# A change to a kernel

A Trainium2 kernel in raw Bass. Each change is traced through the code before it is run; then its result is given, and at the end why.

## The inputs

From the reference program:

~~~python
D_MODEL = 2048
BATCH = 1
SEQ = 256
DEPTH = 1
N_MIXERS = 4
GROUP_WIDTH = D_MODEL // N_MIXERS
N_HEADS_GLA = 4
N_HEADS_GDN = 4
N_POOL_GROUPS = 4
N_HEADS_FOX = 4
HEAD_DIM = GROUP_WIDTH // 4
GLA_KEY_DIM = HEAD_DIM // 2
GLA_GATE_RANK = 16
GLA_GATE_TAU = 16.0
GDN_CONV = 4
POOL_WINDOWS = (2, 4, 8, 16)
POOL_GROUP_DIM = GROUP_WIDTH // N_POOL_GROUPS
CHUNK = 64
FOX_BLOCK = 128
D_FF = 256 * int(math.ceil(8 * D_MODEL / 3 / 256))
FFN_CONV = 3
EPS = 1e-6
IN_SPLITS = (
    N_HEADS_GLA * GLA_KEY_DIM,
    N_HEADS_GLA * GLA_KEY_DIM,
    GROUP_WIDTH,
    GROUP_WIDTH,
    GLA_GATE_RANK,
    3 * GROUP_WIDTH,
    GROUP_WIDTH,
    N_HEADS_GDN,
    N_HEADS_GDN,
    GROUP_WIDTH,
    GROUP_WIDTH,
    GROUP_WIDTH,
    GROUP_WIDTH,
    N_HEADS_FOX,
)
IN_WIDTH = sum(IN_SPLITS)
SPLIT_IDX = tuple(sum(IN_SPLITS[:i + 1]) for i in range(len(IN_SPLITS) - 1))
HEAD_DIM_2 = 64
NSA_HEADS = 16
NSA_KV_HEADS = 2
NSA_HPG = NSA_HEADS // NSA_KV_HEADS
NEG = -1e30
def setup_inputs(seed=0):
    out = dict(first_inputs(seed))
    for name, value in second_inputs(seed + 1).items():
        if name != "x":
            out[name + "_2"] = value
    return out
def setup_inputs(seed=0):
    import zlib
    import numpy as np
    out = dict(_drawn_inputs(seed))
    spreads = {}
    factors = {'gla_w_lr': 3.4,
     'gla_b_lr': 8.0,
     'gla_norm': 4.491,
     'gdn_a_log': 6.163,
     'gdn_norm': 5.134,
     'pool_scale': 3.726,
     'fox_f_bias': 116.848,
     'ffn_conv_b': 8.0,
     'attn_norm_2': 7.218,
     'cmp_pos_k_2': 8.0,
     'sinks_2': 38.136,
     'ffn_norm_2': 41.7,
     'final_norm_2': 22.082,
     'cmp_pos_v_2': 8.0}
    for name, (base, spread) in spreads.items():
        noise = np.random.default_rng([zlib.crc32(name.encode()), seed]).standard_normal(out[name].shape)
        drawn = base * np.exp(spread * noise) if base else spread * noise
        out[name] = jnp.asarray(drawn.astype(out[name].dtype))
    for name, factor in factors.items():
        out[name] = (out[name] * factor).astype(out[name].dtype)
    return out
~~~

## The kernel

This version passes the check below. Parts that the changes do not touch are left out, as marked.

~~~python
from contextlib import ExitStack
import concourse.bass as bass
import numpy as np
from concourse import mybir
ALU = mybir.AluOpType
ACT = mybir.ActivationFunctionType
F32 = mybir.dt.float32
I32 = mybir.dt.int32
U32 = mybir.dt.uint32
X_AXIS = mybir.AxisListType.X
P = 128
T = 256
NT = T // P
# ... lines 14 to 20 left out
CH = 64
SUB = 16
SUBS = CH // SUB
# ... lines 24 to 28 left out
GLA_Q, GLA_K, GLA_V, GLA_G, GLA_LR = 0, 256, 512, 1024, 1536
GDN_QKV, GDN_G, GDN_B, GDN_A = 1552, 3088, 3600, 3604
POOL_U, FOX_Q, FOX_K, FOX_V, FOX_F, W1 = 3608, 4120, 4632, 5144, 5656, 5660
# ... lines 32 to 45 left out
VEC = {
    "norm_mix": (0, 0, 16), "norm_ffn": (0, 16, 16), "attn_norm": (0, 32, 16), "ffn_norm2": (0, 48, 16),
    "gdn_conv": (0, 64, 48), "gla_b": (0, 112, 2), "gla_norm": (0, 114, 1), "gdn_norm": (0, 115, 1), "pool_scale": (0, 116, 4),
# ... lines 49 to 54 left out
def tables():
    i = np.arange(P)
    same = (i[:, None] // CH) == (i[None, :] // CH)
# ... lines 58 to 69 left out
    row, col = i[:, None] % CH, np.arange(CH)[None, :]
    cols["gla_mask"] = (row <= col) & (row // SUB == col // SUB)
    spread = np.zeros((P, P + SUB))
    spread[:CH, SUB - 1:CH:SUB] = 1
    spread[CH:, CH + SUB - 1:P:SUB] = 1
# ... lines 75 to 78 left out
    reset[:, ::CH] = 0
# ... lines 80 to 95 left out
    at, off = {}, 0
    for name, c in cols.items():
        at[name] = (off, c.shape[1])
        off += c.shape[1]
    return at, np.concatenate([np.asarray(c, np.float32) for c in cols.values()], axis=1)
TAB_AT, TAB = tables()
# ... lines 102 to 110 stand in the diff
    "start_pe": (("bias_rows_ps", 1), ("vec_T", 1), ("mod_sum", 6), ("gate_sum", 4)),
    "late_loads": (("cmp_w_in", 16 * 6), ("wq_in", 0)),
    "start_act": (("cond", 1), ("vcols", 2), ("gate_out", 4), ("down_p1", 2), ("out2_p1", 2)),
    "seven_vec": (("down_sums", 1 + 4 * 44 + 14), ("out2_sums", 0)),
# ... lines 115 to 121 stand in the diff
    def __init__(self, eng, at, own):
        self.eng, self.at, self.own, self.n, self.turn = eng, at, own, {}, None
    def __call__(self, ins, name=None, wait=True):
        name = name or self.own
        ins.then_inc(self.at(name, 0)[0], 1)
        self.n[name] = self.n.get(name, 0) + 1
# ... lines 128 to 131 left out
        self.per, self.turn, self.before = per, i, dict(self.n)
# ... lines 133 to 138 left out
def build(nc, a, out, scratch, shifted):
    ctx = ExitStack()
    sb = lambda n, s, d=F32: ctx.enter_context(nc.sbuf_tensor(n, s, d))
    sems = {}
    def sem(name):
        name = STEP_OF[name][0] if name in STEP_OF else name
        if name not in sems:
            sems[name] = ctx.enter_context(nc.semaphore(name))
        return sems[name]
    def at(name, n):
        return sem(name), n + STEP_OF[name][1] if name in STEP_OF else n
    tab = sb("tab", [P, TAB.shape[1]])
# ... lines 151 to 155 left out
    vc = lambda name, k=0, n=1: vcols[:, VEC[name][0], VEC[name][1] + k:VEC[name][1] + k + n]
# ... lines 157 to 163 left out
    proj = sb("proj", [P, NT, W1])
# ... lines 165 to 169 left out
    flat_proj = proj[:].rearrange("p t n -> p (t n)")
    def carve(base, sizes):
        views, off = {}, 0
        for name, shape in sizes.items():
            n = int(np.prod(shape))
            v = base[:, off:off + n]
            if len(shape) == 2:
                v = v.rearrange("p (a b) -> p a b", b=shape[1])
            elif len(shape) == 3:
                v = v.rearrange("p (a b c) -> p a b c", b=shape[1], c=shape[2])
            views[name] = v
            off += n
        assert off <= base.shape[1], (off, base.shape)
# ... lines 183 to 192 left out
    mod |= carve(flat_proj[:, 3128:], {"late": (4, 2, MB)})
# ... lines 194 to 196 left out
    pair_buf = lambda n: (gla["pair"][:, 0], flat_hT[:, 0:1024], gla["pair"][:, 1], flat_hT[:, 1024:2048])[n]
    pair_view = lambda n: pair_buf(n).rearrange("p (s b t) -> p s b t", s=8, b=T // SUB)
    key_blocks = lambda t, i: proj[:, t, POOL_U + 512 * i:POOL_U + 512 * (i + 1)].rearrange("p (c m) -> p c m", c=4)
    far_scratch = proj[:, :, POOL_U + 1536:POOL_U + 1920]
    far_k = lambda i: far_scratch[:, :, 32 * i * (i - 1):32 * i * (i + 1)].rearrange("p g (c s) -> p g c s", c=4)
    far_q = proj[:, :, GLA_Q:GLA_Q + 192].rearrange("p g (c b t) -> p g c b t", c=4, b=SUBS - 1)
    gate_pairs = gates[:].rearrange("p g (q b n) -> p (g q) b n", b=2, n=NB)
    w_lr = pool["w_lr"][0:16, 0, :]
# ... lines 205 to 210 stand in the diff
    TURNS += [(GDN_QKV + 256 * j, P, 2, "vec") for j in range(6)] + [(GDN_G, P, 2, "act"), (GDN_G + 256, P, 2, "act")]
    FOX_T, POOL_T, GLA_T, GDN_T = 0, 4, 6, 11
    turn_bank = lambda g: g % 4 if g < GDN_T else 4 + g % 2
    def turn_taken(g):
        who = TURNS[g][3]
        return sem("turn_" + who), sum(t[3] == who for t in TURNS[:g + 1])
    gdn = carve(arena[:], {
        "in": (12, 260), "conv": (12, T), "gate": (4, T), "sq": (8, T), "beta": (1, 8), "z": (1, 8), "e": (1, 8), "l": (1, 8), "u1": (1, 8),
# ... lines 219 to 238 left out
    def s_blocks(lo, hi):
        first, home = [h for h in S_HOME if h[0] <= lo][-1]
        assert NB * (hi - first) <= home.shape[1]
# ... lines 242 to 280 left out
    in2_cols = lambda pos: slice(NB * IN2[pos], min(NB * IN2[pos] + NB, W2))
# ... lines 282 to 322 left out
    def _(sp):
# ... lines 324 to 387 left out
        for half in range(2):
# ... lines 389 to 445 left out
        for t in range(NT):
            for half in range(2):
                cols = slice(D // 2 * half, D // 2 * (half + 1))
# ... lines 449 to 452 left out
    def _(pool_eng):
        def mod_load(cols, j):
            pool_eng.dma_start(mod["ring"][:, j % 4], w_mod[:, 2 * j:2 * j + 2, cols]).then_inc(sem(f"mod_slot{j % 4}"), 16)
        for j in range(4):
            mod_load(slice(0, MB), j)
        pool_eng.memset(gates[:], 0.0).then_inc(sem("gates_zero"), 1)
        for j in range(4, MOD_UNITS):
            pool_eng.wait_ge(*at("mod_used", j - 3))
            mod_load(slice(0, MB), j)
        def mod_turn(i, paced):
            for j in range(MOD_UNITS):
                pool_eng.wait_ge(*at("mod_used", i * MOD_UNITS + (j - 3)))
                if paced:
                    pool_eng.wait_ge(*at("unit_used", i * 5 + (5 * j // MOD_UNITS - 8)))
                pool_eng.sem_inc(sem("pool_turn"), 1)
                mod_load(bass.ds(i * MB, MB), j)
        with pool_eng.Fori(1, SLOTS) as i:
            mod_turn(i, False)
        with pool_eng.Fori(SLOTS, 10) as i:
            mod_turn(i, True)
        plink = Chain(pool_eng, at, "pool_chain")
        pool_eng.wait_ge(*at("unit_used", SLOTS * BLK["out1"]))
        pu, pw, pw2 = pool["u"], pool["w"], pool["w2"]
        N = T + 16
        for buf in (pu, pw, pw2):
            ins = pool_eng.memset(buf[:, :, 0:16], 0.0)
            plink(ins, "pool_zero")
        g0, n0 = turn_taken(POOL_T + 1)
        pool_eng.wait_ge(g0, n0)
        plink(pool_eng.tensor_tensor(pw[:, :, 1:N], pu[:, :, 1:N], pu[:, :, 0:N - 1], ALU.add))
        plink(pool_eng.tensor_tensor(pw2[:, 1:4, 2:N], pw[:, 1:4, 2:N], pw[:, 1:4, 0:N - 2], ALU.add))
        plink(pool_eng.tensor_tensor(pw[:, 2:4, 4:N], pw2[:, 2:4, 4:N], pw2[:, 2:4, 0:N - 4], ALU.add))
        plink(pool_eng.tensor_tensor(pw2[:, 3:4, 8:N], pw[:, 3:4, 8:N], pw[:, 3:4, 0:N - 8], ALU.add))
        inv = tb("pool_inv").rearrange("p (g n) -> p g n", n=16)
        for g, win in enumerate(WINS):
            src = (pw, pw2)[g % 2]
            plink(pool_eng.tensor_tensor(src[:, g, 16:32], src[:, g, 16:32], inv[:, g, :], ALU.mult))
# ... lines 490 to 496 stand in the diff
                if n or j >= 4:
                    pool_eng.wait_ge(*at("mod_used", MOD_EARLY + n * MOD_UNITS + j - 3))
                pool_eng.dma_start(mod["late"][:, j % 4], w_mod[:, 2 * j:2 * j + 2, (10 + n) * MB:(11 + n) * MB]).then_inc(sem(f"mod_slot{j % 4}"), 16)
        def q_in(i, past):
            for k, col in enumerate((QA, QB)):
                ins = pool_eng.tensor_copy(hyb["q_in"][:, k], p2[:, :, bass.ds(i * P + (col + P * past), P)])
            ins.then_inc(sem("q_in"), 1)
        def scaled(i, past, u):
            t, br = UNITS[u]
            n = {"cmp": (7, 15)[t]}.get(br, P * (t + 1))
            pool_eng.wait_ge(*at("att_fac", at_unit(i, past, u + 1)))
            p = hyb["p"][:, u % 4, :, 0:n]
            pool_eng.tensor_tensor(p, p, hst["sum"][:, u, :].unsqueeze(2).to_broadcast([P, 2, n]), ALU.mult).then_inc(sem("att_p"), 1)
        def head_pair(i, past, more=True):
            for u in range(NU):
                scaled(i, past, u)
                if u == 0 and more:
                    pool_eng.wait_ge(*(at("att_turned", at_unit(i, past, -3)) if past else at("q_turned", 1)))
                    q_in(i, past + 1)
        pool_eng.wait_ge(*at("evac_act", EVB["in2"] + 2 + 5))
        pool_eng.wait_ge(*at("evac_vec", EVB["in2"] + 2 + 5))
        q_in(0, 0)
        head_pair(0, 0)
        with pool_eng.Fori(0, 6) as i:
            head_pair(i, 1)
        head_pair(0, 7, False)
        def gather(table, g, r, n):
            pool_eng.wait_ge(*at(f"free{n % ROWS}", n // ROWS + 1))
            pool_eng.indirect_dma_start(row_slots[n % ROWS], None, table, bass.IndirectOffsetOnAxis(expert[:, 0, TOP * g + r:TOP * g + r + 1], 0))\
                    .then_inc(sem(f"row{n % ROWS}"), 16)
        pool_eng.wait_ge(*at("experts", 1))
        for r in range(TOP):
            gather(a["peer_u_2"], 0, r, U_ROW(0, r))
        for g in range(GS):
            if g + 1 < GS:
                pool_eng.wait_ge(*at("experts", g + 2))
# ... lines 533 to 537 left out
    def _(act):
        link = Chain(act, at, "act_chain")
        act.wait_ge(*at("eps_in", 1))
        act.wait_ge(*at("c_in", 16))
        act.activation(c_col[:], c_col[:], ACT.Silu).then_inc(sem("cond"), 1)
# ... lines 543 to 566 left out
        def evac(blk, n, dst, tail, tiles=1, col0=0, scale=None):
            def one(turn, cols, b, w):
                act.wait_ge(*at("unit_used", turn + SLOTS * (blk + b + 1)))
                pair = 2 * (b % 2)
                if scale is None:
                    ins = act.copy(dst[:, 0:tiles, cols], ps[:, pair:pair + tiles, 0:w])
                else:
                    ins = act.activation(dst[:, 0, cols], ps[:, pair, 0:w], ACT.Copy, scale=scale)
# ... lines 575 to 578 left out
            if n % 2:
                one(0, slice((n - 1) * NB + col0, n * NB + col0), n - 1, NB)
            if tail:
                one(0, slice(n * NB + col0, n * NB + col0 + tail), n, tail)
# ... lines 583 to 596 left out
        for b in range(SLOTS):
            act.wait_ge(*at("unit_used", SLOTS * (SLOTS - 1) + b + 1))
            act.copy(proj[:, :, FIRST * b:FIRST * (b + 1)], ps[:, 2 * b:2 * b + 2, 0:FIRST]).then_inc(sem("evac_act"), 1)
        evac(BLK["in1"] + SLOTS, 7, proj, W1 - SLOTS * FIRST - 7 * NB, tiles=2, col0=SLOTS * FIRST)
# ... lines 601 to 625 left out
        for g in range(4):
            act.wait_ge(*at("pool_y", 1))
            act.activation(yT[:, 8 + g, :], ps[:, 5 + g // 2, T * (g % 2):T * (g % 2 + 1)], ACT.Copy, scale=vc("pool_scale", g))\
               .then_inc(sem("pool_out"), 1)
        act.wait_ge(*at("fox_out", 4))
        act.wait_ge(*at("fox_pT_out", 4))
        act_turn(act.activation(gla["q"], taken(GLA_T).rearrange("p (h t) -> p h t", h=2), ACT.Copy, scale=DK ** -0.5))
        for j in range(2):
            act_turn(act.copy(gla["gate"][:, 2 * j:2 * j + 2, :], taken(GLA_T + 2 + j).rearrange("p (h t) -> p h t", h=2)))
        log1p_exp(1, gla["e"], gla["e"])
        act.wait_ge(*at("gla_b", 1))
        act.activation(gla["z"], gla["b"], ACT.Exp).then_inc(sem("gla_eb"), 1)
        act.wait_ge(*at("gla_kd", 1))
        act.activation(gla["e"], gla["e"], ACT.Exp).then_inc(sem("gla_ekd"), 1)
        act.wait_ge(*at("far_diff", 1))
# ... lines 641 to 647 stand in the diff
                    act.wait_ge(*at("ke_turned", b + 1))
                    act.copy(gla["ke_tok"][0:CH, 4 * b:4 * b + 4, :], ps[0:CH, 5 + b, :].rearrange("p (n d) -> p n d", d=P)).then_inc(sem("ke_tok"), 1)
        act_table(SILU_TABLE)
        act.wait_ge(*turn_taken(GLA_T + 3))
        act.activation(gla["gate"], gla["gate"], ACT.Silu).then_inc(sem("gla_gate"), 1)
        act_table(EXP_AND_LOG)
# ... lines 654 to 660 left out
        head_norm(0, gla["pair"].rearrange("p a b -> p (a b)")[:, 0:1024])
        act.wait_ge(*at("mix_out", 2))
        gsm = lambda name: gdn[name][:, 0, :]
        by_tile = lambda v: v.rearrange("p (t h) -> p t h", t=NT)
        link(act.activation(gdn["decay"][:, 0, :], small[:, 8:12], ACT.Exp), "gdn_alog")
        log1p_exp(2, gdn["e"], gdn["l"])
        for j in range(2):
# ... lines 668 to 682 stand in the diff
        act_table(EXP_AND_LOG)
        act.wait_ge(*at("qk_sum", 1))
        link(act.activation(gdn["sq"].rearrange("p n t -> p (n t)"), ps[:, 4:8, :].rearrange("p a b -> p (a b)"), ACT.Ln, bias=stat[:, 30:31]), "qk_ln")
        act.activation(gdn["sq"], gdn["sq"], ACT.Exp, scale=-0.5).then_inc(sem("qk_root"), 1)
        act.wait_ge(*at("gdn_cum_out", 1))
        act.activation(gdn["ecum"], gdn["cum"], ACT.Exp).then_inc(sem("gdn_ecum"), 1)
# ... lines 689 to 692 left out
        for c2 in range(2):
            r = slice(CH * c2, CH * (c2 + 1))
# ... lines 695 to 708 left out
        for lv in range(1, len(LEVELS)):
            for j in range(2):
                act.wait_ge(*at("inv_x", 2 * lv - 1 + j))
                act.copy(flat("X")[:, NB * j:NB * (j + 1)], ps[:, 4 + j, :]).then_inc(sem("inv_x_out"), 1)
# ... lines 713 to 742 left out
        def conv_group(i):
# ... lines 744 to 750 left out
            act.activation(ffn["gate"], ffn["gate"], ACT.Silu).then_inc(sem("gate_silu"), 1)
# ... lines 752 to 758 left out
        for half in range(2):
# ... lines 760 to 817 left out
        def attended(i, past, k, u):
            act.wait_ge(*at("att_pv", at_unit(i, past, u + 2)))
            act.copy(yT[:, bass.ds(i + (past + 8 * k), 1), :], ps[:, 6 + k, 0:T].unsqueeze(1)).then_inc(sem("att_out"), 1)
# ... lines 821 to 835 left out
        for half in range(2):
# ... lines 837 to 853 left out
        def take_head(h):
# ... lines 855 to 858 left out
            pair = 4 + 2 * (h % 2)
            act.copy(peer["q"][:, h % 2], ps[:, pair:pair + 2, 0:T]).then_inc(sem("wq_out"), 1)
# ... lines 861 to 890 left out
    def _(pe):
# ... lines 892 to 974 left out
        def turn(g, banks=4):
            col, w, tiles, _ = TURNS[g]
            if g >= 4:
                pe.wait_ge(*turn_taken(g - banks))
# ... lines 979 to 997 left out
        for g in range(FOX_T, POOL_T):
            pe.wait_ge(*turn_taken(g))
# ... lines 1000 to 1026 left out
        pe.wait_ge(*at("pool_delta", 4))
# ... lines 1028 to 1034 left out
        for g in range(GLA_T, GDN_T):
            turn(g)
        pe.wait_ge(*turn_taken(GLA_T + 4))
        pe.wait_ge(*at("mixer_w_in", 32))
        pe.wait_ge(*at("fox_out", 4))
        for g in range(2):
            ins = pe.matmul(ps[:, 4, T * g:T * (g + 1)], w_lr[:, P * g:P * (g + 1)], gla["lr"][0:16, 0, :], start=True, stop=True)
# ... lines 1042 to 1064 left out
        for c in range(4):
            for g in range(2):
                ins = pe.transpose(ps[0:CH, 5 + c // 2, P * (2 * (c % 2) + g):P * (2 * (c % 2) + g + 1)], gla["ke"][:, g, CH * c:CH * (c + 1)], ident)
            if c % 2:
                ins.then_inc(sem("ke_turned"), 1)
        pe.wait_ge(*at("pool_out", 4))
        pe.wait_ge(*turn_taken(GLA_T + 2))
        pe.wait_ge(*turn_taken(GLA_T + 3))
# ... lines 1073 to 1076 left out
        pe.wait_ge(*at("far_in", 1))
        for g in range(2):
            for c in range(4):
                for i in range(1, SUBS):
                    ins = pe.matmul(ps[:, 7, T * g + CH * c + SUB * i:T * g + CH * c + SUB * (i + 1)], key_blocks(g, i - 1)[:, c, :], far_q[:, g, c, i - 1, :],
                                    start=True, stop=True, skip_group_check=True)
        ins.then_inc(sem("far_att"), 1)
        out1_ahead("decays", 2)
        for n in range(4):
# ... lines 1086 to 1092 stand in the diff
            ins.then_inc(sem("pair_used"), 1)
        pe.wait_ge(*at("gla_att", 2))
        pe.wait_ge(*at("gla_v_in", 16 * 8))
        pe.wait_ge(*at("fox_out", 4))
        for c in range(4):
            for h in range(4):
                g, r = h // 2, slice(CH * (h % 2), CH * (h % 2) + CH)
                dst = ps[:, 6 + h % 2, T * g + CH * c:T * g + CH * (c + 1)]
                ins = pe.matmul(dst, gla["v"][r, c, P * h:P * (h + 1)], gla["att"][r, g, CH * c:CH * (c + 1)],
                                start=True, stop=(c == 0), skip_group_check=True)
                if c > 0:
                    if h == 0:
                        pe.wait_ge(*at("gla_state", c))
                    ins = pe.matmul(dst, gla["state"][r, g, :], gla["qe"][r, g, CH * c:CH * (c + 1)],
                                    start=False, stop=True, skip_group_check=True)
            if c < 3:
                for g in range(2):
                    ins2 = pe.matmul(ps[:, 4, T * g:T * (g + 1)], gla["ke_tok"][0:CH, 2 * c + g, :], gla["v"][0:CH, c, T * g:T * (g + 1)],
# ... lines 1111 to 1120 left out
        head_norm(0, gla["pair"].rearrange("p a b -> p (a b)")[:, 0:1024])
        out1_ahead("decays", 6)
        pe.wait_ge(*at("o_ln", 1))
        for g in range(GDN_T, len(TURNS)):
            if g == GDN_T + 2:
# ... lines 1126 to 1128 left out
        tok = lambda n: slice(P * (n // 4), P * (n // 4 + 1))
# ... lines 1130 to 1132 left out
        for g in range(len(TURNS) - 4, len(TURNS)):
            pe.wait_ge(*turn_taken(g))
# ... lines 1135 to 1140 left out
        pe.wait_ge(*at("qk_sq", 1))
# ... lines 1142 to 1145 left out
        for g in (len(TURNS) - 4, len(TURNS) - 3, len(TURNS) - 2, len(TURNS) - 1):
            pe.wait_ge(*turn_taken(g))
# ... lines 1148 to 1150 left out
        pe.wait_ge(*at("gdn_beta", 1))
        pe.wait_ge(*at("qk_ln", 1))
        for i, name in enumerate(("cum", "beta")):
            for n in range(8):
                ins = pe.transpose(ps[:, 2 + 2 * i + n // 4, P * (n % 4):P * (n % 4 + 1)], gsm(name)[:, n:n + 1].to_broadcast([P, P]), ident)
# ... lines 1156 to 1159 left out
        for n in range(8):
            h, t = n % 4, tok(n)
            pe.matmul(ps[:, 4 + n // 4, P * h:P * (h + 1)], gdn["conv"][:, 4 + h, t], gdn["kb"][:, h, t], start=True, stop=True)
            ins = pe.matmul(ps[:, 6 + n // 4, P * h:P * (h + 1)], gdn["conv"][:, 4 + h, t], gdn["conv"][:, h, t], start=True, stop=True)
# ... lines 1164 to 1175 left out
        for lv in range(1, len(LEVELS)):
# ... lines 1177 to 1182 left out
            pe.wait_ge(*at("inv_off", lv))
            for j in range(2):
# ... lines 1185 to 1188 left out
                ins.then_inc(sem("inv_x"), 1)
            for j in range(2):
                pe.wait_ge(*at("inv_x_out", 2 * lv - 1 + j))
# ... lines 1192 to 1196 left out
                ins.then_inc(sem("inv_delta"), 1)
# ... lines 1198 to 1571 left out
    def _(vec):
        link = Chain(vec, at, "vec_chain")
# ... lines 1574 to 1634 left out
        two = lambda v: v.rearrange("p (g k) -> p g k", g=2)
        for q in range(SLOTS):
# ... lines 1637 to 1643 left out
            if q == 0:
# ... lines 1645 to 1647 left out
                link(vec.scalar_tensor_tensor(out=bias_rows, in0=ps[0:32, 6, 0:384], scalar=-1.0, in1=tb("bias_neg")[0:32, :], op0=ALU.mult, op1=ALU.subtract), "bias_rows")
            mod_finish(q + 1, two(mod_col[:, 0:32])[:, :, ks], two(ps[:, 7, FIRST + 8 * q:FIRST + 8 * q + 8]), two(vc("b_mod1", 0, 32))[:, :, ks], vc("norm_mix", KS * q, KS))
# ... lines 1650 to 1664 left out
        link(vec.tensor_tensor(z2, proj[:, :, FOX_F:FOX_F + 4], small[:, 0:4].unsqueeze(1).to_broadcast([P, NT, 4]), ALU.add))
        link(vec.scalar_tensor_tensor(out=fox["e"], in0=fox["z"], scalar=-1.0, in1=fox["z"], op0=ALU.mult, op1=ALU.max), "abs_z")
# ... lines 1667 to 1672 left out
        link(vec.scalar_tensor_tensor(out=fox["z"], in0=fox["z"], scalar=0.0, in1=fox["l"], op0=ALU.min, op1=ALU.subtract), "fox_lf")
# ... lines 1674 to 1676 left out
        neg2 = tb("neg_tri").unsqueeze(1).to_broadcast([P, 2, P])
        for b in range(2):
            rows = ps[:, 5 + b, :].rearrange("p (h t k) -> p h t k", h=2, t=2)
            hh = slice(2 * b, 2 * b + 2)
# ... lines 1681 to 1683 left out
        for h in range(4):
            bank = (4, 7)[h % 2]
            vec.wait_ge(*at("fox_score", h + 1))
            for t in range(NT):
                r = slice((0, P)[t], (P, 3 * P)[t])
                ins = vec.scalar_tensor_tensor(out=fox["logit"][:, h, r], in0=ps[:, bank, r], scalar=fox["cum"][:, 0, 4 * t + h:4 * t + h + 1],
                                               in1=fox["decay"][:, h, r], op0=ALU.add, op1=ALU.subtract)
# ... lines 1691 to 1697 left out
        for t in range(NT):
            r = slice((0, P)[t], (P, 3 * P)[t])
            rec = fox["rec"][:, 0, 4 * t:4 * t + 4].unsqueeze(2).to_broadcast([P, 4, P * (t + 1)])
            link(vec.tensor_tensor(fox["logit"][:, :, r], fox["logit"][:, :, r], rec, ALU.mult), "fox_p")
        vec.wait_ge(*at("mod_sum", SLOTS + 1))
        link(vec.tensor_tensor(mod_col[:, 32:32 + KT], ps[:, 3, 0:KT], vc("b_mod2", 0, KT), ALU.add), "mod_cols")
# ... lines 1704 to 1706 left out
        gv = lambda name: gla[name].rearrange("p a b -> p (a b)")
        vec.wait_ge(*at("fox_pT_out", 4))
        vec_turn(vec.tensor_copy(gla["k"], taken(GLA_T + 1).rearrange("p (h t) -> p h t", h=2)))
        vec_turn(vec.tensor_copy(gla["lr"][0:16, 0, :], taken(GLA_T + 4)[0:16, 0:T]), True)
        vec.wait_ge(*at("gla_z", 1))
        for g in range(2):
            ins = vec.tensor_scalar(gla["z"][:, g, :], ps[:, 4, T * g:T * (g + 1)], vc("gla_b", g), None, ALU.add)
        link(ins, "gla_z_out")
        link(vec.scalar_tensor_tensor(out=gla["e"], in0=gla["z"], scalar=-1.0, in1=gla["z"], op0=ALU.mult, op1=ALU.max), "abs_z")
        vec.wait_ge(*at("ln_z", 2))
        link(vec.scalar_tensor_tensor(out=gla["z"], in0=gla["z"], scalar=0.0, in1=gla["e"], op0=ALU.min, op1=ALU.subtract))
        for g in range(2):
            ins = vec.tensor_tensor_scan(gla["b"][:, g, :], tb("scan_reset"), gla["z"][:, g, :], 0.0, ALU.mult, ALU.add)
        link(ins)
# ... lines 1721 to 1743 stand in the diff
            near = d[:, :, :, 0:8]
            vec.tensor_scalar(near, near, 0.0, None, ALU.min).then_inc(sem("pair_diff"), 1)
        vec.wait_ge(*at("pool_out", 4))
        pair_diff(0)
        vec.wait_ge(*at("mod_sum", SLOTS + 2))
        scale2 = mod_col[:, 32 + KT:64]
        link(vec.tensor_tensor(scale2, ps[:, 7, 0:KT], vc("b_mod2", KT, KT), ALU.add))
        link(vec.scalar_tensor_tensor(out=scale2, in0=scale2, scalar=1.0, in1=vc("norm_ffn", 0, KT), op0=ALU.add, op1=ALU.mult), "mod_cols")
        vec.wait_ge(*at("gla_eb", 1))
        vec.wait_ge(turn_taken(GLA_T)[0], turn_taken(GLA_T)[1])
        link(vec.tensor_tensor(gla["qe"], gla["q"], gla["z"], ALU.mult))
# ... lines 1755 to 1778 stand in the diff
            vec.wait_ge(*at("pair_used", 2 * g + 2))
            near, far = ps[:, 4 + g, 0:T].rearrange("p (c t) -> p c t", c=4), ps[:, 7, T * g:T * (g + 1)].rearrange("p (c t) -> p c t", c=4)
            att = gla["att"][:, g, :].rearrange("p (c t) -> p c t", c=4)
            link(vec.tensor_tensor(att, near, mask, ALU.mult))
            link(vec.tensor_tensor(att[:, :, SUB:CH], att[:, :, SUB:CH], far[:, :, SUB:CH], ALU.add), "gla_att")
        for c in range(3):
            vec.wait_ge(*at("gla_dstate", c + 1))
            for h in range(4):
                g, r = h // 2, slice(CH * (h % 2), CH * (h % 2) + CH)
                st, ds = gla["state"][r, g, :], ps[r, 4, T * g + P * (h % 2):T * g + P * (h % 2 + 1)]
                if c == 0:
                    ins = vec.tensor_copy(st, ds)
                else:
                    last = CH * c + CH - 1
                    ins = vec.scalar_tensor_tensor(out=st, in0=st, scalar=gla["z"][r, g, last:last + 1], in1=ds, op0=ALU.mult, op1=ALU.add)
            link(ins, "gla_state")
        def head_norm(m, sq, gate, norm, y0):
            vec.wait_ge(*at("o_root", m + 1))
            for j in range(2):
                y, two = yT[:, y0 + j:y0 + j + 3:2, :], lambda v: v.rearrange("p (h t) -> p h t", h=2)
                link(vec.scalar_tensor_tensor(out=y, in0=two(ps[:, 6 + j, :]), scalar=vc(norm), in1=two(sq[:, NB * j:NB * (j + 1)]), op0=ALU.mult, op1=ALU.mult))
                link(vec.tensor_tensor(y, y, gate[:, j:j + 3:2, :], ALU.mult), "mix_out")
        vec.wait_ge(*at("gla_gate", 1))
        head_norm(0, gla["pair"].rearrange("p a b -> p (a b)")[:, 0:1024], gla["gate"], "gla_norm", 0)
# ... lines 1803 to 1807 left out
        link(vec.tensor_tensor(by_tile(gsm("z")), proj[:, :, GDN_A:GDN_A + 4], small[:, 4:8].unsqueeze(1).to_broadcast([P, NT, 4]), ALU.add))
        link(vec.scalar_tensor_tensor(out=gdn["e"], in0=gdn["z"], scalar=-1.0, in1=gdn["z"], op0=ALU.mult, op1=ALU.max), "abs_z")
        for j in range(6):
            vec_turn(vec.tensor_copy(gdn["in"][:, 2 * j:2 * j + 2, 4:T + 4], taken(GDN_T + j).rearrange("p (h t) -> p h t", h=2)), j == 5)
# ... lines 1812 to 1814 left out
        link(vec.tensor_tensor(gdn["g"], gdn["e"], gdn["g"], ALU.subtract))
        link(vec.reciprocal(gdn["u1"], gdn["u1"]))
        link(vec.tensor_tensor(gdn["g"], gdn["g"], gdn["u1"], ALU.mult))
        link(vec.tensor_tensor(gdn["g"], gdn["g"], gdn["l"], ALU.add))
        link(vec.scalar_tensor_tensor(out=gdn["z"], in0=gdn["z"], scalar=0.0, in1=gdn["g"], op0=ALU.max, op1=ALU.add))
        vec.wait_ge(*at("gdn_alog", 1))
        link(vec.scalar_tensor_tensor(out=by_tile(gsm("g")), in0=by_tile(gsm("z")), scalar=-1.0,
# ... lines 1822 to 1828 stand in the diff
        def out1_part(i, units, bank, name):
            vec.wait_ge(*at("unit_used", SLOTS * BLK["out1"] + units))
            r = slice(NB * i, NB * (i + 1))
            for t in range(NT):
                ins = vec.tensor_tensor(part_y[:, t, :], ps[:, bank + t, :], gates[:, 0, r], ALU.mult)
            link(ins, name)
            link(vec.tensor_tensor(x[:, :, r], x[:, :, r], part_y, ALU.add))
# ... lines 1836 to 1840 left out
        vec.wait_ge(*at("qk_root", 1))
        q4, k4 = gdn["conv"][:, 0:4, :], gdn["conv"][:, 4:8, :]
        link(vec.scalar_tensor_tensor(out=q4, in0=q4, scalar=HD ** -0.5, in1=gdn["sq"][:, 0:4, :], op0=ALU.mult, op1=ALU.mult), "qk_norm")
        link(vec.tensor_tensor(k4, k4, gdn["sq"][:, 4:8, :], ALU.mult), "qk_norm")
        vec.wait_ge(*at("gdn_rows", 1))
        vec.wait_ge(*at("turn_act", turn_taken(len(TURNS) - 1)[1]))
# ... lines 1847 to 1849 left out
        for t in range(2):
            link(vec.tensor_tensor(gdn["kb"][:, :, P * t:P * (t + 1)], gdn["conv"][:, 4:8, P * t:P * (t + 1)],
                                   ps[:, 4 + t, :].rearrange("p (h t) -> p h t", h=4), ALU.mult), "kb_out")
        for n in range(8):
            ins = vec.tensor_scalar(gdn["dT"][:, n, :], gdn["rows"][:, n, :], gsm("cum")[:, n:n + 1], 0.0, ALU.subtract, ALU.min)
        for c2 in range(2):
            r = slice(CH * c2, CH * (c2 + 1))
            ins = vec.tensor_tensor(gdn["fac"][r, c2, :], gdn["rows"][r, :, CH * c2 + CH - 1], gsm("cum")[r, :], ALU.subtract)
        link(ins, "gdn_diff")
        vec.wait_ge(*at("gdn_ecum", 1))
        link(vec.tensor_tensor(gdn["u1"], gdn["beta"], gdn["ecum"], ALU.mult), "gdn_bg")
        vec.wait_ge(*at("gdn_dT", 1))
        wide = lambda name: tb(name).unsqueeze(1).to_broadcast([P, 8, P])
        link(vec.tensor_tensor(gdn["dT"], gdn["dT"], wide("tri_chunk"), ALU.mult))
        vec.wait_ge(*at("gdn_kk", 1))
        for j in range(2):
            r = slice(NB * j, NB * (j + 1))
# ... lines 1867 to 1871 left out
        link(vec.tensor_tensor(gdn["invT"], wide("ident"), gdn["off"], ALU.subtract), "invT_out")
# ... lines 1873 to 1877 left out
        for t in range(2):
            r = slice(P * t, P * (t + 1))
            link(vec.tensor_tensor(gdn["conv"][:, 0:4, r], gdn["conv"][:, 0:4, r], gdn["erows"][:, 4 * t:4 * t + 4, :], ALU.mult), "q_decayed")
        link(vec.tensor_tensor(gdn["off"], gdn["LT"], wide(f"level{LEVELS[1]}"), ALU.mult), "inv_off")
        for lv in range(1, len(LEVELS)):
            last = lv == len(LEVELS) - 1
            if not last:
                vec.wait_ge(*at("inv_x", 2 * lv))
                link(vec.tensor_tensor(gdn["off"], gdn["LT"], wide(f"level{LEVELS[lv + 1]}"), ALU.mult), "inv_off")
            for j in range(2):
                r = slice(NB * j, NB * (j + 1))
                vec.wait_ge(*at("inv_delta", 2 * lv - 1 + j))
                ins = vec.tensor_tensor(flat("invT")[:, r], flat("invT")[:, r], ps[:, j, :], ALU.subtract)
                if not last:
                    ins = vec.tensor_tensor(flat("inv")[:, r], flat("inv")[:, r], ps[:, 6 + j, :], ALU.subtract)
# ... lines 1893 to 1932 left out
        def weight_sums(q):
# ... lines 1934 to 1941 left out
            link(vec.tensor_tensor(w["S4"], a12, w["S2"], ALU.subtract), "w_sums", wait=False)
        def token_sums(q):
# ... lines 1944 to 1947 left out
            link(vec.tensor_tensor(to("T1"), h(0, 1), h(0, 0), ALU.subtract), "h_sums", wait=False)
            link(vec.tensor_tensor(to("T3"), h(1, 1), h(0, 1), ALU.subtract), "h_sums")
            link(vec.tensor_tensor(to("T2"), h(1, 1), to("T1"), ALU.subtract), "h_sums")
            link(vec.tensor_tensor(to("T4"), to("T2"), h(1, 0), ALU.subtract), "h_sums", wait=False)
# ... lines 1952 to 2020 left out
        def four_sums(b, t, name):
            link(vec.tensor_tensor(t[:, 0, :], b[:, 1, :], b[:, 0, :], ALU.subtract), name, wait=False)
            link(vec.tensor_tensor(t[:, 2, :], b[:, 3, :], b[:, 1, :], ALU.subtract), name)
            link(vec.tensor_tensor(t[:, 1, :], b[:, 3, :], t[:, 0, :], ALU.subtract), name)
            link(vec.tensor_tensor(t[:, 3, :], t[:, 1, :], b[:, 2, :], ALU.subtract), name, wait=False)
# ... lines 2026 to 2043 left out
        def gated(half, n):
            t = n % 2
            pair = corner[:, 1 + 2 * t:3 + 2 * t, :]
# ... lines 2047 to 2080 left out
        def twice(kinds, blocks):
            vec.wait_ge(*at("evac_act", EVB["in2"] + 2 + blocks))
# ... lines 2083 to 2183 left out
        def out2_part_sum(half, to, left, name, op=ALU.add):
# ... lines 2185 to 2339 left out
def kernel(**inputs):
# ... lines 2341 to 2344 left out
    for name, value in inputs.items():
        v = np.ascontiguousarray(value)
        shape = [n for n in v.shape if n != 1]
        if name in VECTORS:
            shape = [int(np.prod(v.shape))]
# ... lines 2350 to 2362 left out
~~~

## The check

Each version is built for the chip and then run in the instruction-level simulator with its race detector on. The run must end, and the outputs must be finite and agree with the reference within bounds. A version can fail by a data race, a semaphore race, a deadlock, NaN or inf, wrong values, a read of memory that it has not written, or a refusal by the build. The simulator fills memory that was never written with NaN and refuses most reads of bytes that still belong to an earlier tile.

## Change 1, to the kernel above

~~~diff
--- before.py
+++ after.py
@@ -102,9 +102,10 @@
 STEPS = {
     "fox_vec": (("fox_lf", 1), ("fox_cum_out", 1), ("fox_logit", 4), ("fox_max", 1), ("fox_p", 2), ("w_sums", 0)),
     "gla_vec": (("gla_z_out", 1), ("gla_b", 1), ("gla_kd", 1), ("gla_ke", 1), ("gate_conv", 0)),
+    "pool_own": (("pool_delta", 4), ("far_zero", 1), ("last_diff", 1), ("far_in", 1), ("last_pair_q", 1), ("conv_v_sum", 1)),
     "gla_act": (("gla_eb", 1), ("gla_ekd", 1), ("gla_gate", 1), ("up_p1", 0)),
     "gdn_pe": (("qk_sum", 1), ("gdn_cum", 1), ("gdn_rows", 1), ("gdn_kk", 1), ("k_turned", 1), ("v_turned", 1), ("inv_turned", 1)),
-    "gdn_act": (("gdn_alog", 1), ("conv0", 1), ("conv_silu", 1), ("qk_sq", 1), ("gdn_gate", 1), ("gdn_beta", 1), ("qk_ln", 1), ("qk_root", 1), ("gdn_ecum", 1),
+    "gdn_act": (("gdn_alog", 1), ("conv0", 1), ("conv_silu", 1), ("qk_sq", 1), ("conv_v", 1), ("gdn_gate", 1), ("gdn_beta", 1), ("qk_ln", 1), ("qk_root", 1), ("gdn_ecum", 1),
                 ("gdn_erows", 1), ("gdn_dT", 1), ("gdn_fac", 1), ("k_scaled", 1), ("inv_out", 1)),
     "gdn_vec": (("gdn_g", 1), ("conv_sum", 1), ("out1_part0", 1), ("gdn_cum_out", 1), ("out1_part1", 1), ("qk_norm", 2), ("gdn_rows_out", 1), ("kb_out", 2),
                 ("gdn_diff", 1), ("gdn_bg", 1), ("attn_out", 1), ("h_sums", 16), ("act_out", 0)),
@@ -115,7 +116,7 @@
 }
 STEPS |= {f"load{s}": ((f"mod_slot{s}", 12 * 2 * 16), (f"row{s}", 0)) for s in range(4)}
 STEPS |= {f"reuse{s}": ((name, n), (f"free{s}", 0)) for s, (name, n) in enumerate((
-    ("pair_diff", 4), ("pair_exp", 4), ("pair_q", 4), ("pair_used", 4), ("inv_off", 5), ("inv_x", 10), ("inv_x_out", 10), ("inv_delta", 10)))}
+    ("pair_diff", 3), ("pair_exp", 4), ("pair_q", 3), ("pair_used", 4), ("inv_off", 5), ("inv_x", 10), ("inv_x_out", 10), ("inv_delta", 10)))}
 STEPS |= {"reuse8": (("inv_new", 10), ("weights", 0))}
 STEP_OF = {name: (shared, sum(n for _, n in steps[:j])) for shared, steps in STEPS.items() for j, (name, _) in enumerate(steps)}
 class Chain:
@@ -205,6 +206,16 @@
     gla = carve(arena[:], {
         "q": (2, T), "k": (2, T), "gate": (4, T), "lr": (1, T), "z": (2, T), "e": (2, T), "b": (2, T), "pair": (2, 2048),
         "v": (4, 512), "att": (2, T), "qe": (2, T), "ke": (2, T), "ke_tok": (8, P), "state": (2, P)})
+    def pair(n):
+        g, half = n // 2, n % 2
+        blocks = lambda v: gla[v][:, g, :].rearrange("p (b t) -> p b t", t=SUB)
+        w = SUB - 8 * half
+        shape = [P, 8, T // SUB, w]
+        late = lambda v: blocks(v)[:, :, 8 * half:SUB].unsqueeze(1).to_broadcast(shape)
+        early = lambda v: blocks(v)[:, :, 8 * half:8 * half + 8].rearrange("p b s -> p s b").unsqueeze(3).to_broadcast(shape)
+        return pair_view(n), late, early
+    by_block = lambda v: v.rearrange("p g (c b t) -> p g c b t", c=4, b=SUBS)
+    by_chunk = lambda v: v.rearrange("p g (c t) -> p g c t", c=4)
     TURNS = [(FOX_Q, P, 2, "act"), (FOX_Q + 256, P, 2, "act"), (FOX_K, P, 2, "vec"), (FOX_K + 256, P, 2, "vec"),
              (POOL_U, P, 2, "vec"), (POOL_U + 256, P, 2, "vec"),
              (GLA_Q, P, 2, "act"), (GLA_K, P, 2, "vec"), (GLA_G, P, 2, "act"), (GLA_G + 256, P, 2, "act"), (GLA_LR, 16, 1, "vec")]
@@ -490,7 +501,35 @@
             plink(pool_eng.tensor_scalar(src[:, g, 32:N], src[:, g, 32:N], 1.0 / win, None, ALU.mult))
             plink(pool_eng.tensor_tensor(src[:, g, 16:N], src[:, g, 16:N], pu[:, g, 16:N], ALU.subtract), "pool_delta")
         pool_eng.wait_ge(*at("fox_out", 4))
-        pool_eng.memset(proj[:, :, POOL_U:POOL_U + 1536], 0.0).then_inc(sem("far_zero"), 1)
+        plink(pool_eng.memset(proj[:, :, POOL_U:POOL_U + 1536], 0.0), "far_zero")
+        pool_eng.wait_ge(*at("pool_out", 4))
+        pool_eng.wait_ge(*at("gla_b", 1))
+        d, late, early = pair(3)
+        plink(pool_eng.tensor_tensor(d, late("b"), early("b"), ALU.subtract))
+        near = d[:, :, :, 0:8]
+        plink(pool_eng.tensor_scalar(near, near, 0.0, None, ALU.min), "last_diff")
+        pool_eng.wait_ge(*at("far_exp", 1))
+        pool_eng.wait_ge(*turn_taken(GLA_T))
+        k4 = by_chunk(gla["k"])
+        for i in range(1, SUBS):
+            for h in range(2):
+                r = slice(CH * h, CH * (h + 1))
+                for g in range(2):
+                    pool_eng.tensor_tensor(key_blocks(g, i - 1)[r, :, CH * h:CH * h + SUB * i], far_k(i)[r, g], k4[r, g, :, 0:SUB * i], ALU.mult)
+        for g in range(2):
+            ins = pool_eng.tensor_tensor(far_q[:, g], far_q[:, g], by_block(gla["q"])[:, g, :, 1:SUBS, :], ALU.mult)
+        plink(ins, "far_in")
+        pool_eng.wait_ge(*at("pair_exp", 4))
+        plink(pool_eng.tensor_tensor(d, d, early("k"), ALU.mult))
+        plink(pool_eng.tensor_tensor(d, d, late("q"), ALU.mult), "last_pair_q")
+        pool_eng.wait_ge(*turn_taken(GDN_T + 5))
+        conv_v, term = gdn["conv"][:, 8:12, :], gdn["u"].rearrange("p (i h) c -> p i (h c)", i=4)
+        for j in range(4):
+            for i in range(4):
+                ins = pool_eng.tensor_scalar((term if j else conv_v)[:, i, :], gdn["in"][:, 8 + i, 1 + j:T + 1 + j], vc("gdn_conv", 12 * j + 8 + i), None, ALU.mult)
+            plink(ins)
+            if j:
+                plink(pool_eng.tensor_tensor(conv_v, conv_v, term, ALU.add), "conv_v_sum" if j == 3 else None)
         pool_eng.wait_ge(*at("mix_out", 4))
         for n in range(2):
             for j in range(MOD_UNITS):
@@ -641,7 +680,7 @@
         act.activation(far_scratch, far_scratch, ACT.Exp)
         act.activation(proj[:, :, GLA_Q:GLA_Q + 192], proj[:, :, GLA_Q:GLA_Q + 192], ACT.Exp).then_inc(sem("far_exp"), 1)
         for n in range(4):
-            act.wait_ge(*at("pair_diff", n + 1))
+            act.wait_ge(*(at("pair_diff", n + 1) if n < 3 else at("last_diff", 1)))
             act.activation(pair_buf(n), pair_buf(n), ACT.Exp).then_inc(sem("pair_exp"), 1)
             if n == 1:
                 for b in range(2):
@@ -668,15 +707,17 @@
             act_turn(act.copy(gdn["gate"][:, 2 * j:2 * j + 2, :], taken(GDN_T + 6 + j).rearrange("p (h t) -> p h t", h=2)))
         g0, n0 = turn_taken(GDN_T + 5)
         act.wait_ge(g0, n0)
-        for i in range(12):
+        for i in range(8):
             ins = act.activation(gdn["conv"][:, i, :], gdn["in"][:, i, 1:T + 1], ACT.Copy, scale=vc("gdn_conv", i))
         link(ins, "conv0")
         for q in range(2):
             act.wait_ge(*at("gate_sum", q + 1))
             act.copy(gate_pairs[:, q], ps[:, 4 + 2 * q:6 + 2 * q, :]).then_inc(sem("gate_out"), 1)
         act.wait_ge(*at("conv_sum", 1))
-        link(act.activation(gdn["conv"], gdn["conv"], ACT.Silu), "conv_silu")
+        link(act.activation(gdn["conv"][:, 0:8, :], gdn["conv"][:, 0:8, :], ACT.Silu), "conv_silu")
         act.activation(gdn["sq"], gdn["conv"][:, 0:8, :], ACT.Square).then_inc(sem("qk_sq"), 1)
+        act.wait_ge(*at("conv_v_sum", 1))
+        link(act.activation(gdn["conv"][:, 8:12, :], gdn["conv"][:, 8:12, :], ACT.Silu), "conv_v")
         act.wait_ge(*turn_taken(GDN_T + 7))
         link(act.activation(gdn["gate"], gdn["gate"], ACT.Silu), "gdn_gate")
         act.activation(by_tile(gsm("beta")), proj[:, :, GDN_B:GDN_B + 4], ACT.Sigmoid).then_inc(sem("gdn_beta"), 1)
@@ -1086,7 +1127,7 @@
             g, half = n // 2, n % 2
             d = pair_view(n)
             dst = ps[:, 4 + g, 0:T].rearrange("p (b t) -> p b t", t=SUB)[:, :, 8 * half:SUB]
-            pe.wait_ge(*at("pair_q", n + 1))
+            pe.wait_ge(*(at("pair_q", n + 1) if n < 3 else at("last_pair_q", 1)))
             for s in range(8):
                 key = 8 * half + s
                 ins = pe.matmul(dst, tb("spread")[:, SUB - 1 - key:SUB - 1 - key + P], d[:, s], start=(key == 0), stop=(key == SUB - 1), skip_group_check=True)
@@ -1721,23 +1762,13 @@
         link(vec.tensor_scalar(gla["b"], gla["b"], 1.0 / 16.0, None, ALU.mult), "gla_b")
         bc = gv("b").rearrange("p (n t) -> p n t", t=CH)
         link(vec.tensor_tensor(gv("e").rearrange("p (n t) -> p n t", t=CH), bc[:, :, CH - 1:CH].to_broadcast([P, 8, CH]), bc, ALU.subtract), "gla_kd")
-        by_block = lambda v: v.rearrange("p g (c b t) -> p g c b t", c=4, b=SUBS)
-        by_chunk = lambda v: v.rearrange("p g (c t) -> p g c t", c=4)
-        b5, b4, k4 = by_block(gla["b"]), by_chunk(gla["b"]), by_chunk(gla["k"])
+        b5, b4 = by_block(gla["b"]), by_chunk(gla["b"])
         vec.wait_ge(*at("turned", GLA_T + 5))
         for g in range(2):
             vec.tensor_tensor(far_q[:, g], b5[:, g, :, 1:SUBS, :], b5[:, g, :, 0:SUBS - 1, SUB - 1:SUB].to_broadcast([P, 4, SUBS - 1, SUB]), ALU.subtract)
         for i in range(1, SUBS):
             ins = vec.tensor_tensor(far_k(i), b4[:, :, :, SUB * i - 1:SUB * i].to_broadcast([P, 2, 4, SUB * i]), b4[:, :, :, 0:SUB * i], ALU.subtract)
         link(ins, "far_diff")
-        def pair(n):
-            g, half = n // 2, n % 2
-            blocks = lambda v: gla[v][:, g, :].rearrange("p (b t) -> p b t", t=SUB)
-            w = SUB - 8 * half
-            shape = [P, 8, T // SUB, w]
-            late = lambda v: blocks(v)[:, :, 8 * half:SUB].unsqueeze(1).to_broadcast(shape)
-            early = lambda v: blocks(v)[:, :, 8 * half:8 * half + 8].rearrange("p b s -> p s b").unsqueeze(3).to_broadcast(shape)
-            return pair_view(n), late, early
         def pair_diff(n):
             d, late, early = pair(n)
             link(vec.tensor_tensor(d, late("b"), early("b"), ALU.subtract))
@@ -1755,24 +1786,12 @@
         vec.wait_ge(*at("gla_ekd", 1))
         link(vec.tensor_tensor(gla["ke"], gla["k"], gla["e"], ALU.mult), "gla_ke")
         pair_diff(1)
-        vec.wait_ge(*at("far_exp", 1))
-        vec.wait_ge(*at("far_zero", 1))
-        for i in range(1, SUBS):
-            for h in range(2):
-                r = slice(CH * h, CH * (h + 1))
-                for g in range(2):
-                    vec.tensor_tensor(key_blocks(g, i - 1)[r, :, CH * h:CH * h + SUB * i], far_k(i)[r, g], k4[r, g, :, 0:SUB * i], ALU.mult)
-        for g in range(2):
-            ins = vec.tensor_tensor(far_q[:, g], far_q[:, g], by_block(gla["q"])[:, g, :, 1:SUBS, :], ALU.mult)
-        link(ins, "far_in")
         pair_diff(2)
-        for n in range(4):
+        for n in range(3):
             d, late, early = pair(n)
             vec.wait_ge(*at("pair_exp", n + 1))
             link(vec.tensor_tensor(d, d, early("k"), ALU.mult))
             vec.tensor_tensor(d, d, late("q"), ALU.mult).then_inc(sem("pair_q"), 1)
-            if n == 0:
-                pair_diff(3)
         mask = tb("gla_mask").unsqueeze(1).to_broadcast([P, 4, CH])
         vec.wait_ge(*at("far_att", 1))
         for g in range(2):
@@ -1822,7 +1841,7 @@
                                       in1=gdn["decay"].to_broadcast([P, NT, 4]), op0=ALU.mult, op1=ALU.mult), "gdn_g")
         vec.wait_ge(*at("conv0", 1))
         for j in range(1, 4):
-            for i in range(12):
+            for i in range(8):
                 ins = vec.scalar_tensor_tensor(out=gdn["conv"][:, i, :], in0=gdn["in"][:, i, 1 + j:T + 1 + j], scalar=vc("gdn_conv", 12 * j + i),
                                                in1=gdn["conv"][:, i, :], op0=ALU.mult, op1=ALU.add)
             link(ins, "conv_sum" if j == 3 else None)
~~~

### Trace

1. Hunks in order.
- H1: new shared semaphore `pool_own` with steps pool_delta 4, far_zero 1, last_diff 1, far_in 1, last_pair_q 1, conv_v_sum 1. `gdn_act` gains `conv_v`.
- H2: `pair_diff` and `pair_q` budgets on reuse0 and reuse2 drop from 4 to 3.
- H3: `pair`, `by_block`, `by_chunk` move to builder scope.
- H4: GpSimd takes pair 3 (`flat_hT[:, 1024:2048]`), the `key_blocks` and `far_q` products, and the convolution of channels 8 to 11, with `gdn["u"]` as `term`.
- H5: ScalarE waits `last_diff` for n=3.
- H6: ScalarE tap 0 and Silu cover 0:8; a second Silu covers 8:12 after `conv_v_sum`.
- H7: TensorE waits `last_pair_q` for n=3.
- H8, H9: VectorE loses the helpers, the far block and pair 3.
- H10: VectorE taps cover 8 channels.

2. `pool_own` values. Offsets: pool_delta 0, far_zero 4, last_diff 5, far_in 6, last_pair_q 7, conv_v_sum 8. GpSimd increments in program order: four `pool_delta` (1 to 4), memset (5), min (6), `far_q` product (7), `late("q")` product (8), add of j=3 (9). Waits: TensorE `pool_delta` 4 is 4, ScalarE `last_diff` 1 is 6, TensorE `far_in` 1 is 7, `last_pair_q` 1 is 8, ScalarE `conv_v_sum` 1 is 9. All match, and one engine increments. The waiting part of `Chain.__call__` is left out; its `wait=True` default and use mark it as increment then wait.

3. `gdn_act`. New offsets: conv0 1, conv_silu 2, qk_sq 3, conv_v 4, gdn_gate 5, gdn_beta 6. ScalarE order: conv_silu reaches 3, qk_sq 4, conv_v 5, gdn_gate 6, gdn_beta 7. The order of the table equals the order of the code. `qk_sq` uses a bare `then_inc`, yet `conv_v` waits for absolute value 4+1=5, which needs both increments.

4. reuse0 and reuse2. VectorE now calls `pair_diff` for 0, 1, 2: three increments; the `pair_q` loop gives three. `free0` and `free2` start at 3, in agreement. `pair_exp` stays at four, with GpSimd waiting for 4.

5. Cycle among waits? ScalarE: far_exp, then n=0, 1 (needs `ke_turned`), 2, then `last_diff`. GpSimd gives `last_diff` after `pool_out` 4 and `gla_b` 1, both earlier than `far_exp`. TensorE turns `ke` before waiting `far_in`, and the latest wait that `far_in` needs is `far_exp`. `last_pair_q` needs `pair_exp` 4, which needs `last_diff`, already given. VectorE's `pair_diff(2)` no longer stands behind the far block. `conv_v_sum` needs `turn_taken(GDN_T + 5)`, the sixth VectorE copy, which precedes VectorE's wait on `conv0`. No wait points forward to its own waiter.

6. Pair 3 on GpSimd. n=3: g=1, half=1, w=8, shape [128, 8, 16, 8] = 1024 values, the size of `pair_buf(3)`. It reads `gla["b"]` after `gla_b`, the final scaling. Who last used `flat_hT[:, 1024:2048]`? Before, VectorE wrote it after `pool_out` 4, `far_exp` and `pair_exp` 1; now only `fox_out` 4, `pool_out` 4 and `gla_b` precede it. The earlier owners of those bytes are left out. `pool_out` 4 is the guard that the printed VectorE code sets ahead of all `pair_diff` calls, and GpSimd repeats it. The chain is subtract, min (6), ScalarE Exp, `pair_exp` 4, two linked products, TensorE at 8.

7. Reads of k and q. `gla["q"]`: `turn_taken(GLA_T)` is waited. `gla["k"]` is copied by VectorE at `taken(GLA_T + 1)`; the next `vec_turn(..., True)` and the links up to `gla_b` follow it, and GpSimd waits `gla_b`.

8. Far block. The memset over `POOL_U:POOL_U + 1536` is linked; the Trainium skill, "GPSIMD Engine Reference", says that consecutive Pool instructions are no barrier between cores. Writes: i=1, h=0: partitions 0:64, columns 0:16; i=1, h=1: partitions 64:128, columns 64:80; i=3, h=1: columns 64:112 of block 2. Twelve disjoint regions, inside 128 columns. Inputs `far_k(i)[r, g]` and `k4[r, g]` start on the output's partition, 0 or 64. `far_k` lies at `POOL_U + 1536` upward, read after `far_exp`. Only the last `far_q` product increments; the same page states that an instruction completes when all eight cores are done, and each core runs its share in order, so value 7 covers the earlier unlinked products. The removed waits, `far_exp` and `far_zero`, are both reproduced on GpSimd. VectorE's later `far_att` wait implies `far_in`.

9. Legality. Every new GpSimd operand is in SBUF. Min by immediate, a `[P,1]` pointer scalar from `vcols`, and patterns of three free dims with a zero step are new on this engine; the Trainium skill does not say that any is refused, and the decision rests with builder code that is not printed. Two-input broadcast operands already appear in `scaled`.

10. Convolution of v. j=0 writes `conv[:, 8+i]` from `in[:, 8+i, 1:257]` with weight 8+i. j=1 writes `term[:, i]` from `2:258`, weight 20+i, links, adds. j=3 reads `4:260` of 260, weight 44+i, at most 47 of 48. These are the indices of the removed taps. Each add is linked before the next j overwrites `term`. Data columns 4:260 are covered by the turn wait; the zeroing of columns 1:4 is left out, and ScalarE's tap 0 relied on the same wait.

11. Do the new writes hit live GLA bytes? `gdn` and `gla` are both carved from `arena`. GLA offsets in values: q 0, k 512, gate 1024 to 2048, lr to 2304, z, e, b to 3840, pair 3840 to 7936, v to 9984, att, qe, ke to 11520, ke_tok to 12544, state to 12800. GDN: in 0 to 3120, conv 3120 to 6192, so `conv_v` is 5168 to 6192, inside `pair`. The last printed users of `pair` are the `head_norm(0, ...)` calls on `[:, 0:1024]` (3840 to 4864) and the TensorE pair matmuls. VectorE's copies into `gdn["in"]` follow its `head_norm(0)` links, which follow `o_root` and `pair_used` 4. GpSimd waits for those copies, so all GLA use of `arena` precedes its writes.

12. `term`. The shape and place of `gdn["u"]` are left out. The rearrange needs 1024 values per partition to give [4, 256]; eight groups of 128 fit. If it shares bytes with something live between the turns and `conv_v_sum` (`part_y`, `sq`), the printed lines do not show it. GpSimd writes it before every read, and its later producers follow the inverse, after `conv_v`.

13. Readers of `conv[:, 8:12]`. The TensorE v turn is left out; the printed TensorE waits `gdn_beta` (7) and `qk_ln` now lie above `conv_v` (5), and `v_turned` follows `gdn_rows` in `gdn_pe`. VectorE and ScalarE touch only 0:8 meanwhile, disjoint from 8:12.

14. Weighing. Counts agree, no cycle appears, and indices match. The riskiest new accesses are the earlier write of `pair_buf(3)`, closed by `pool_eng.wait_ge(*at("pool_out", 4))`, and the writes into `conv_v` and `term`, closed by `pool_eng.wait_ge(*turn_taken(GDN_T + 5))`. A race through unprinted aliasing or a refused GpSimd form stays possible; the printed lines point to a pass.

Verdict before the run: it passes the check (chance of passing: 62 in 100).

### Result

The version failed with a data race.

~~~text
RaceCondition: Serialization hazard (Pool instruction with Q7 core 0 reading SBUF partitions 64-79 then Pool instruction with Q7 core 4 reading SBUF partitions 64-79): the earlier instruction is Pool instruction #120 and engine Pool is only synchronized with Pool instructions through #108 when the current instruction issues; two Q7 cores both reading, or both writing, the same 16 SBUF partitions at the same time can corrupt data and hang the Pool engine (seen on trn2 hardware). Make the Pool engine wait for the earlier instruction's completion before it issues the current one.
Earlier instruction:
I-838 :  PL TensorTensor out=[dt.float32@proj_set+734836:[[11320, 64], [128, 4], [1, 48]]] in=[dt.float32@proj_set+735476:[[11320, 64], [1, 192]], dt.float32@arena_set+819968:[[12800, 64], [64, 4], [1, 48]]] op=AluOpType.mult 
Current instruction:
I-839 :  PL TensorTensor out=[dt.float32@proj_set:[[11320, 128], [1, 192]]] in=[dt.float32@proj_set:[[11320, 128], [1, 192]], dt.float32@arena_set+16:[[12800, 128], [64, 4], [1, 48]]] op=AluOpType.mult 
~~~

## Trying a fix

The message names two Pool products. Instruction #120 (I-838) reads and writes 64 partitions starting at 64; it is the twelfth `key_blocks` product, i=3, h=1, g=1. I-839 is the first `far_q` product, on 128 partitions. Cores are counted from the operand's start, so core 0 has partitions 64-79 in I-838 and core 4 has them in I-839. The last wait covers only #108, the linked min; #109 to #120 are the twelve products. Change 1 set this off by moving the far block from VectorE to Pool with no link between its two loops. The h=0 and h=1 products need none among themselves: the two halves share no partitions, within one half the same core takes the same partitions, and the written regions are disjoint. A repair can make Pool wait for #120 before `far_q`. The printed convolution and pair operands start at partition 0.

~~~diff
--- before.py
+++ after.py
@@ -516,5 +516,6 @@
                 r = slice(CH * h, CH * (h + 1))
                 for g in range(2):
-                    pool_eng.tensor_tensor(key_blocks(g, i - 1)[r, :, CH * h:CH * h + SUB * i], far_k(i)[r, g], k4[r, g, :, 0:SUB * i], ALU.mult)
+                    ins = pool_eng.tensor_tensor(key_blocks(g, i - 1)[r, :, CH * h:CH * h + SUB * i], far_k(i)[r, g], k4[r, g, :, 0:SUB * i], ALU.mult)
+        plink(ins)
         for g in range(2):
             ins = pool_eng.tensor_tensor(far_q[:, g], far_q[:, g], by_block(gla["q"])[:, g, :, 1:SUBS, :], ALU.mult)
~~~

The link makes Pool wait for #120, and each core finishes its earlier share before it, so no core 0 to 3 is still on partitions 64 to 127 when `far_q` starts. The increment goes to `pool_chain`, like the other unnamed links, so the `pool_own` values stay. The wait depends on Pool alone and closes no cycle. The main risk is a hidden later fault: the left-out place of `gdn["u"]` may overlap live bytes. That keeps the chance moderate. Chance of passing: 77 in 100.

The patched version passed the check.

The run confirms that a Pool wait between the twelve products and `far_q` clears the report; the patched version was not run on a chip. The patch cures the fault and keeps all the work that the change moved. It gives up only the overlap of the last `key_blocks` products with the first `far_q` product across cores. No other printed Pool compute instruction starts above partition 0. The concern over `gdn["u"]` rested on left-out lines, and no fault showed there.

## Why change 1 failed

The deciding rule comes from the message: two Q7 cores must not both read, or both write, the same 16 partitions at once, whichever bytes they touch. Program order on Pool does not keep the cores apart. In the original kernel these products ran on VectorE, where no Q7 core serves them, so they needed no such wait. The message reports corruption and hangs seen on trn2.

The trace in hindsight. Step 8 saw the unlinked products and the start partition "0 or 64", then closed with "each core runs its share in order, so value 7 covers the earlier unlinked products". That answers when TensorE may read; it never asks whether the last `key_blocks` product and the first `far_q` product overlap in time. Unstated behind it were a fixed mapping, in which a partition has the same core in every instruction, and the view that disjoint outputs need no wait. The fixed mapping does not hold for an operand that starts at 64.

The printed signs: `r = slice(CH * h, CH * (h + 1))` starts a Pool instruction at partition 64, and the full-width `far_q` product follows with no `plink`, while the other printed GpSimd tensor products start at partition 0.

Step 14 therefore ranked the wrong accesses: the pair 3 write and the `conv_v` writes stay as they were in the patched version, which passed. The counts and offsets of steps 2, 3, 4, 10 and 11 recount correctly. The trace named no second fault, and the run showed none.

To carry over. When instructions on a partition slice that starts above 0 move to GpSimd, check each Pool instruction, before or after them, that covers any of those partitions from a different start. Where both read, or both write, the same 16 partitions, the later one must be issued only after a wait for the earlier one's completion or an explicit drain, even where both only read and the bytes are disjoint.
